# A change to a kernel

A Trainium2 kernel in Tile. Each change is traced through the code before it is run; then its result is given, and at the end why.

## The inputs

From the reference program:

~~~python
D_MODEL = 1024
BATCH = 1
SEQ = 512
DEPTH = 1
HEAD_DIM = D_MODEL // 16
RET_HEADS = 8
NSA_HEADS = 8
NSA_KV_GROUPS = 2
HEADS_PER_GROUP = NSA_HEADS // NSA_KV_GROUPS
RET_WIDTH = RET_HEADS * HEAD_DIM
NSA_WIDTH = NSA_HEADS * HEAD_DIM
MIX_WIDTH = RET_WIDTH + NSA_WIDTH
KV_WIDTH = NSA_KV_GROUPS * HEAD_DIM
RET_CHUNK = 128
RET_ROPE_BASE = 10000.0
NSA_ROPE_BASE = 500000.0
ROPE_DIM = HEAD_DIM // 4
CMP_BLOCK = 32
CMP_STRIDE = 16
CMP_HIDDEN = 256
SLC_BLOCK = 64
SLC_TOPK = 16
WINDOW = 512
NSA_QBLK = 64
NEG = -1e30
BIG = 1e9
EPS = 1e-6
SPLITS = (RET_WIDTH, RET_WIDTH, RET_WIDTH, RET_WIDTH, NSA_WIDTH, 6 * KV_WIDTH, 3 * NSA_HEADS, NSA_WIDTH)
PROJ_WIDTH = sum(SPLITS)
CHUNK = 64
HEAD_DIM_2 = 64
H_SB = 8
H_CH = 8
W_SB = H_SB * HEAD_DIM_2
W_CH = H_CH * HEAD_DIM_2
MIX_WIDTH_2 = W_SB + W_CH
LOOKBACK = 8
BAND = (LOOKBACK + 1) * CHUNK
REL_CLIP = 128
Q_BLOCK = 128
D_FF = 2816
PLE_DIM = 256
NEG_INF = -1e30
_drawn_inputs = setup_inputs
def setup_inputs(seed=0):
    out = dict(first_inputs(seed))
    for name, value in second_inputs(seed + 1).items():
        if name != "x":
            out[name + "_2"] = value
    return out
def setup_inputs(seed=0):
    import zlib
    import numpy as np
    out = dict(_drawn_inputs(seed))
    spreads = {}
    factors = {'g_post': 2.729,
     'cmp_pe_k': 8.0,
     'cmp_w1_k': 2.773,
     'cmp_w2_k': 2.838,
     'cmp_pe_v': 4.865,
     'rel_bias_2': 8.0,
     'g_ffn2_pre_2': 2.855,
     'g_ffn2_post_2': 4.161}
    for name, (base, spread) in spreads.items():
        noise = np.random.default_rng([zlib.crc32(name.encode()), seed]).standard_normal(out[name].shape)
        drawn = base * np.exp(spread * noise) if base else spread * noise
        out[name] = __import__('jax').numpy.asarray(drawn.astype(out[name].dtype))
    for name, factor in factors.items():
        out[name] = (out[name] * factor).astype(out[name].dtype)
    return out
~~~

## The kernel

This version passes the check below. Parts that the changes do not touch are left out, as marked.

~~~python
import math
from contextlib import ExitStack
import numpy as np
import concourse.bass as bass
import concourse.tile as tile
from concourse import mybir
from concourse.bass_utils import run_bass_kernel_spmd as _run
F32 = mybir.dt.float32
F32R = mybir.dt.float32r
I32 = mybir.dt.int32
AF = mybir.ActivationFunctionType
ALU = mybir.AluOpType
AX = mybir.AxisListType
PSUM = bass.MemoryType.PSUM
P = 128
SEQ = 512
D = 1024
NT = SEQ // P
HD = 64
D_FF = 2816
# ... lines 21 to 29 stand in the diff
    if a.shape[1] < 1024:
        a = np.concatenate([a, np.zeros((P, 1024 - a.shape[1]), np.float32)], axis=1)
    return a
def _nsa_perm():
    return np.concatenate([np.arange(h * HD, (h + 1) * HD) for p in range(4) for h in (p, p + 4)])
def weight_items():
    items = []
    def tm(name, src, cols, nks, rows=None):
        k0 = 0
        for i, nk in enumerate(nks):
            def f(inp, k0=k0, nk=nk):
                w = inp[src][0]
                if rows is not None:
                    w = w[rows]
                return _tm(w, cols, k0, nk)
            items.append(((name, i), f))
            k0 += nk
    r = np.arange
    two = [2] * 4
    perm = _nsa_perm()
    for part in (1, 0):
        for h in range(2):
            c0 = part * D + h * 512
# ... lines 53 to 62 stand in the diff
                w = inp[s][0][i * 512:(i + 1) * 512]
                return w.reshape(4, P, 256).transpose(1, 0, 2).reshape(P, 1024)
            items.append((("w1" + which, i), f))
    def f2(inp):
        a = np.stack([inp["cmp_w2_" + s][0].reshape(2, P, HD) for s in "kv"])
# ... lines 68 to 73 stand in the diff
    for i in range(4):
        tm(("rg", i), "w_in", r(1536 + i * P, 1536 + (i + 1) * P), [8])
    for i in range(4):
        tm(("ng", i), "w_in", 3352 + perm[i * P:(i + 1) * P], [8])
    out_rows = np.concatenate([np.arange(512), 512 + perm])
# ... lines 79 to 109 left out
def const_tables():
    a = np.zeros((P, C1_W), np.float32)
# ... lines 112 to 118 stand in the diff
    gq = np.exp(t[:, None] * lg[None, :]) * HD ** -0.5
    gk = np.exp(-t[:, None] * lg[None, :])
    a[:, 896:928] = gq.reshape(NT, P, 8).transpose(1, 0, 2).reshape(P, 32)
# ... lines 122 to 128 stand in the diff
    a[:, 1128] = (i >= 31)
    a[:, 1129] = -0.5
    b = np.zeros((P, C2_W), np.float32)
# ... lines 132 to 138 stand in the diff
    f = lambda s: np.asarray(inp[s])
    host = {k: np.asarray(v) for k, v in inp.items()}
    out = {"wpack": np.stack([fn(host) for _, fn in ITEMS])}
    out["x"] = f("x")[0]
    out["ct"] = np.ascontiguousarray(f("c")[0].reshape(8, P).T)
# ... lines 144 to 155 left out
    rb = f("rel_bias_2")[0]
# ... lines 157 to 164 left out
class Prog:
    def __init__(self, ctx, nc, tc, a, out, dbg=None, stop=None):
        self.nc, self.tc, self.a, self.out = nc, tc, a, out
# ... lines 168 to 174 stand in the diff
        self.split_at = 0
        self.get_at = 0
        self.raw = {}
        self.hl = {}
        self.RA, self.SA = 6, 2
    def name(self, s):
        self.n += 1
        return f"{s}_{self.n}"
    def U(self, shape, dt=F32, s="u"):
        return self.sb.tile(shape, dt, name=self.name(s), tag="u", bufs=N_UNITS)
    def S(self, shape, dt=F32, s="s"):
        return self.sb.tile(shape, dt, name=self.name(s), tag="s", bufs=N_SMALL)
    def T(self, shape, dt=F32, s="t", bufs=12):
        return self.sb.tile(shape, dt, name=self.name(s), tag="t", bufs=bufs)
# ... lines 189 to 196 stand in the diff
            self.nc.sync.dma_start(t, self.a["wpack"][self.dma_at])
            self.raw[self.dma_at] = t
            self.dma_at += 1
# ... lines 200 to 221 left out
    def mm3(self, out, ah, al, bh, bl, start, stop):
        mm = self.nc.tensor.matmul
        mm(out, ah, bh, start=start, stop=False)
        mm(out, ah, bl, start=False, stop=False)
        mm(out, al, bh, start=False, stop=stop)
    def tm_group(self, name, nks, lhs, banks, ncols=512, tail=0, done=None):
        toks = list(range(len(banks)))
        nk_all = sum(nks)
        k = 0
        def one(it, kk, kg, t):
            h, l = it
            ah, al = lhs(kg, t)
            c = slice(kk * ncols, (kk + 1) * ncols)
            self.mm3(banks[t][:, :ncols], ah, al, h[:, c], l[:, c], kg == 0, kg == nk_all - 1)
        n = len(nks)
        for i in range(n - tail):
            it = self.get((name, i))
            for kk in range(nks[i]):
                for t in toks:
                    one(it, kk, k + kk, t)
                    yield
            k += nks[i]
        if tail:
            its = [self.get((name, i)) for i in range(n - tail, n)]
            for t in toks:
                kg = k
                for it, nk in zip(its, nks[n - tail:]):
                    for kk in range(nk):
                        one(it, kk, kg, t)
                        kg += 1
                        yield
                if done:
                    done(t)
        elif done:
            for t in toks:
                done(t)
    def fm_tile(self, name, xh, xl, bank, c0=0, c1=512, it=None):
# ... lines 259 to 261 left out
        mm = self.nc.tensor.matmul
# ... lines 263 to 269 left out
    def bank_transpose(self, src, xh, xl, t):
        nc = self.nc
        for q in range(2):
            b = self.B("tp")
            for j in range(4):
                k = 4 * q + j
                nc.tensor.transpose(b[:, j * P:(j + 1) * P], src[:, k * P:(k + 1) * P], self.ident)
            for u in range(2):
                hv = xh[2 * q + u][:, :, t * P:(t + 1) * P]
                lv = xl[2 * q + u][:, :, t * P:(t + 1) * P]
                bv = b[:, u * 256:(u + 1) * 256].rearrange("p (k c) -> p k c", k=2)
                nc.scalar.activation(hv, bv, AF.Copy)
                nc.vector.tensor_tensor(lv, bv, hv.bitcast(F32), op=ALU.subtract)
    def new_x(self):
        return ([self.U([P, 2, 512], F32R, "xh") for _ in range(4)], [self.U([P, 2, 512], F32R, "xl") for _ in range(4)])
    def row(self, s, off=0):
        t = self.U([P, 1024], F32, "row")
        src = self.a[s]
        self.nc.gpsimd.dma_start(t, bass.AP(tensor=src.tensor, offset=src.offset + off, ap=[[0, P], [1, 1024]]))
        return t
    def rstd(self, ss, n, eps=EPS):
        r = self.T([P, 1])
        self.nc.gpsimd.tensor_scalar(r, ss, 1.0 / n, eps, op0=ALU.mult, op1=ALU.add)
        r2 = self.T([P, 1])
        self.nc.gpsimd.tensor_tensor(r2, r, self.nh, op=ALU.pow)
        return r2
# ... lines 296 to 300 left out
        b.ss = self.T([P, NT, 4], F32, "ss")
        b.fg, b.x, b.xn, b.r = {}, {}, {}, {}
        b.xh = b.xl = None
        return b
    def post_half(self, b, t, h, bank, gate=None):
# ... lines 306 to 309 left out
        junk = self.S([P, 512], F32, "junk")
        nc.scalar.activation(junk, src, AF.Square, accum_out=b.ss[:, t, h:h + 1])
        nc.vector.tensor_tensor(b.fg[t][:, h * 512:(h + 1) * 512], src, b.grow[:, h * 512:(h + 1) * 512], op=ALU.mult)
    def post_stage(self, b, t, stage):
# ... lines 314 to 318 left out
        elif stage == 2:
# ... lines 320 to 328 left out
            junk = b.fg[t]
# ... lines 330 to 350 left out
    def load_x(self, b):
        for t in range(NT):
            b.x[t] = self.U([P, 1024], F32, "xres")
            self.nc.gpsimd.dma_start(b.x[t], b.xsrc(t))
# ... lines 355 to 362 left out
        for _ in group(done):
# ... lines 364 to 370 left out
def run_all(g):
    for _ in g:
        pass
def weave(main, fill, ratio=1.0):
    acc = 0.0
    for n in main:
        acc += ratio * (1 if n is None else n)
        while acc >= 1.0:
            acc -= 1.0
            next(fill, None)
def chain(*gs):
    for g in gs:
        yield from g
def bview(ap, shape):
    return ap.to_broadcast(shape)
class Part1(Prog):
    def load_consts(self):
# ... lines 388 to 395 stand in the diff
        o = C1[key] - P
        return self.k1[:, o:o + w]
    def rope_tables(self):
        nc = self.nc
        pi = self.C([P, 5], I32, "pos")
# ... lines 401 to 444 left out
    def modulation(self, part, cb, epilogue):
        for h in range(2):
            b = self.B("ada")
            yield from self.tm_group(("ada", part, h), [2] * 4, lambda k, t: (self.ch[:, k, :], self.cl[:, k, :]), [b])
            epilogue(h, b)
# ... lines 450 to 462 stand in the diff
        self.ch = self.U([P, 8, P], F32R, "ch")
        self.cl = self.U([P, 8, P], F32R, "cl")
# ... lines 465 to 499 stand in the diff
            hv = dh[u][:, :, t * P:(t + 1) * P]
            lv = dl[u][:, :, t * P:(t + 1) * P]
            bv = b[:, u * 256:(u + 1) * 256].rearrange("p (k c) -> p k c", k=2)
            nc.scalar.activation(hv, bv, AF.Copy)
            nc.vector.tensor_tensor(lv, bv, hv.bitcast(F32), op=ALU.subtract)
    def rot_ret(self, bank, dec, t):
        nc = self.nc
        qs = self.S([P, 8, 2, 32], F32, "qs")
# ... lines 508 to 512 left out
        cs, sn = self.cosd[:, t], self.sind[:, t]
# ... lines 514 to 521 left out
    def rot16(self, qs, n, t, rows=P):
# ... lines 523 to 525 left out
        cs = self.cos16[:rows, t].rearrange("p a c -> p (a c)")
# ... lines 527 to 532 left out
    def two(self, s):
        return [self.U([P, 2, 512], F32R, s) for _ in range(2)]
    def proj_ret(self):
        nc = self.nc
        self.qh, self.ql, self.kh, self.kl = (self.two(s) for s in ("qh", "ql", "kh", "kl"))
        self.rv = [self.U([P, 8, 128], F32R, "rv") for _ in range(NT)]
        decq, deck = self.k1s("decq", 32), self.k1s("deck", 32)
        def rot(banks, dec, dh, dl):
            for t in range(NT):
                r = self.rot_ret(banks[t], dec, t)
                yield
                self.tr4(r, dh, dl, t)
                yield
        def vout(banks):
            for t in range(NT):
# ... lines 548 to 550 left out
                nc.vector.tensor_scalar(m, m, 1.0 / 64, None, op0=ALU.mult)
                vs = self.S([P, 8, 64], F32, "vs")
                nc.vector.tensor_tensor(vs, v3, m[:, :, None].to_broadcast([P, 8, 64]), op=ALU.subtract)
                nc.scalar.activation(self.rv[t][:, :, 0:64], vs, AF.Copy)
                nc.vector.tensor_tensor(self.rv[t][:, :, 64:128], vs, self.rv[t][:, :, 0:64].bitcast(F32), op=ALU.subtract)
# ... lines 556 to 567 stand in the diff
        self.nqh, self.nql = self.two("nqh"), self.two("nql")
        b = [self.B("nq") for _ in range(NT)]
        yield from self.tm_group("nq", [2] * 4, self.lhs_x, b)
# ... lines 571 to 577 stand in the diff
            nq_out(t)
            yield
        self.kTh = self.U([P, 2, 512], F32R, "kTh")
        self.kTl = self.U([P, 2, 512], F32R, "kTl")
        self.vsw = [self.U([P, 2, 2, 2, 128], F32R, "vsw") for _ in range(2)]
        b = [self.B("kvsw") for _ in range(NT)]
        yield from self.tm_group("kvsw", [2] * 4, self.lhs_x, b)
        for t in range(NT):
            v = b[t].rearrange("p (s kv c) -> p s kv c", s=2, kv=2)
            ks = self.S([P, 4, 64], F32, "ks")
            nc.scalar.activation(ks.rearrange("p (s g) c -> p s (g c)", s=2), v[:, :, 0, :], AF.Copy)
            vv = v[:, :, 1, :].rearrange("p s (g c) -> p s g c", g=2)
            vh = self.vsw[t // 2][:, t % 2, :, :, 0:64]
            nc.scalar.activation(vh, vv, AF.Copy)
            nc.vector.tensor_tensor(self.vsw[t // 2][:, t % 2, :, :, 64:128], vv, vh.bitcast(F32), op=ALU.subtract)
# ... lines 593 to 598 stand in the diff
        self.gl = self.C([P, NT, 24], F32, "gl")
        for t in range(NT):
# ... lines 601 to 607 stand in the diff
                for par in range(2):
                    src = tp[g * 64:(g + 1) * 64, 0:256].rearrange("p (kv m two) -> p kv m two", kv=2, two=2)[:, :, :, par]
                    dst = self.K2[par * 64:(par + 1) * 64, :, g, t * 64:(t + 1) * 64]
                    if par == 0:
                        nc.scalar.activation(dst, src, AF.Copy)
# ... lines 613 to 615 left out
    def compress(self):
# ... lines 617 to 620 left out
        for kv in range(2):
# ... lines 622 to 628 left out
            for u in range(2):
                v = Ff[:, u * 8:(u + 1) * 8].rearrange("p m g n -> p m (g n)")
                nc.scalar.activation(fs[u][:, :, 0, :], v, AF.Copy)
                nc.vector.tensor_tensor(fs[u][:, :, 1, :], v, fs[u][:, :, 0, :].bitcast(F32), op=ALU.subtract)
            FS.append(fs)
# ... lines 634 to 640 stand in the diff
                    m = i * 4 + m4
# ... lines 642 to 649 left out
            tmp = self.S([P, 256], F32, "hf")
            hs = self.S([P, 256], F32, "hs")
# ... lines 652 to 663 stand in the diff
            hid.append((hh, hl))
            yield
# ... lines 666 to 672 stand in the diff
                c = slice(kv * 128 + j * 64, kv * 128 + (j + 1) * 64)
                sel = (lambda z: z[:, j].rearrange("p r n -> p (r n)")[:, 0:M])
                self.mm3(b[0:M, 0:64], sel(hh), sel(hl), wh[:, c], wl[:, c], j == 0, j == 1)
            outs.append(b)
# ... lines 677 to 683 stand in the diff
        nc.gpsimd.memset(self.bdh.bitcast(F32), 0.0)
        nc.gpsimd.memset(self.bdl.bitcast(F32), 0.0)
        for g in range(2):
            r, c = slice(g * 64, g * 64 + 64), slice(g * 32, g * 32 + 32)
            nc.scalar.activation(self.bdh[r, c], tp[0:64, c], AF.Copy)
# ... lines 689 to 693 left out
    def blocks(self, pt):
        H, L, Z = pt
        yield 0, H[:, 0:512], L[:, 0:512]
        yield 1, H[:, 512:896], L[:, 512:896]
# ... lines 698 to 704 stand in the diff
        h, l = {"X": (H[:, 0:512], L[:, 0:512]), "Y": (H[:, 512:1024], L[:, 512:1024]), "Z": (Z[:, 0, :], Z[:, 1, :])}[piece]
        nc.scalar.activation(h, src, AF.Copy)
        nc.vector.tensor_tensor(l, src, h.bitcast(F32), op=ALU.subtract)
    def av(self, bank, pt, v, start, stop):
        for jb, h, l in self.blocks(pt):
# ... lines 710 to 718 left out
    def qk_t(self, bank, c0, jb, qh, ql, kh, kl, rows, first=True):
# ... lines 720 to 722 left out
        mm = self.nc.tensor.matmul
        skip = not first
        mm(o, kh[rows, kc], qh[rows, q], start=first, stop=False, skip_group_check=skip)
        mm(o, kh[rows, kc], ql[rows, q], start=False, stop=False, skip_group_check=skip)
# ... lines 727 to 733 stand in the diff
            if len(srcs) > 1:
                if i == 0:
                    acc = sq
                else:
                    nc.vector.tensor_tensor(acc, acc, sq, op=ALU.add)
# ... lines 739 to 744 left out
        nc.vector.tensor_scalar(vf, b[:, 0:NT * n], 1.0 / count, eps, op0=ALU.mult, op1=ALU.add)
# ... lines 746 to 752 stand in the diff
                                   v.rearrange("p t n -> p (t n)")[:, :, None].to_broadcast([P, NT * n, w]))
# ... lines 754 to 756 left out
    def retention(self):
# ... lines 758 to 760 left out
        self.o_ret = [self.U([P, 2, 512], F32, "oret") for _ in range(2)]
        pts = {}
        banks = {}
        def scores(h, piece):
# ... lines 765 to 771 stand in the diff
                d = b.rearrange("p (a c) -> p a c", a=4)[:, 0:4:3, :]
                nc.vector.tensor_tensor(d, d, rmask[:, None, :].to_broadcast([P, 2, P]), op=ALU.mult)
                self.pt_split(pts[h], "Y", b)
            else:
                jb = 0 if piece == "X" else 2
                self.qk_t(b, 0, jb, qh, ql, kh, kl, r)
# ... lines 778 to 784 stand in the diff
        rs = {}
        def norm_a(p):
            rs[p] = self.feature_rstd([self.o_ret[p // 2][:, p % 2]], ones64[:, 0:P:64], 2, HD, 1e-5)
# ... lines 788 to 811 left out
    def sm_scores(self, st, it, qh, ql, kh, kl, rows, add):
# ... lines 813 to 819 stand in the diff
        mm(b[:, :n], ql[rows, q], kh[rows, 0:n], start=False, stop=True)
        pr = self.S([P, 512], F32, "pr")
        m = st["m"]
        i0, i1 = b[:, :n], add(it)
        o = pr[:, :n]
        if len(i1.shape) == 3:
# ... lines 826 to 834 stand in the diff
        m, pr, n = st["m"], st["p"][it], (it + 1) * P
        nc.vector.reciprocal(m[:, it, 3:4], m[:, it, 2:3])
        if gate is None:
            nc.vector.tensor_scalar(pr[:, :n], pr[:, :n], m[:, it, 3:4], None, op0=ALU.mult)
        else:
            nc.vector.tensor_scalar(pr[:, :n], pr[:, :n], m[:, it, 3:4], gate(it), op0=ALU.mult, op1=ALU.mult)
    def sm_trans(self, st, piece):
# ... lines 842 to 848 stand in the diff
            bl = [(1, 1), (1, 2), (1, 3), (3, 3)]
        else:
            bl = [(2, 2), (2, 3)]
        for n, (jb, it) in enumerate(bl):
# ... lines 853 to 875 left out
    def cmp_attention(self):
        nc = self.nc
        e = self.S([P, NT * 24], F32, "ge")
        glf = self.gl.rearrange("p t c -> p (t c)")
        nc.scalar.activation(e, glf, AF.Exp, scale=-1.0)
        nc.vector.tensor_scalar(e, e, 1.0, None, op0=ALU.add)
        nc.vector.reciprocal(glf, e)
# ... lines 883 to 891 stand in the diff
                         self.bdh, self.bdl, True, True)
            s = self.S([P, 8, 32], F32, "cs")
            cm = self.k1s("cmask", 128)[:, t * 32:(t + 1) * 32]
# ... lines 895 to 903 stand in the diff
            gv = gates[:, t, :, 0].rearrange("p (g q) -> p q g", g=2)
            nc.vector.tensor_tensor(mv, mv, gv, op=ALU.mult)
            if t == 0:
                nc.vector.tensor_scalar(m[:, :, 2], m[:, :, 2], vis, None, op0=ALU.mult)
            nc.vector.tensor_tensor(s, s, m[:, :, 2:3].to_broadcast([P, 8, 32]), op=ALU.mult)
            sf = s.rearrange("p h n -> p (h n)")
            for u in range(2):
                nc.tensor.transpose(tps[u][:, t * P:(t + 1) * P], sf[:, u * P:(u + 1) * P], self.ident)
            yield
        self.pch = self.U([P, 2, 512], F32R, "pch")
        self.pcl = self.U([P, 2, 512], F32R, "pcl")
        for u in range(2):
            nc.scalar.activation(self.pch[:, u], tps[u], AF.Copy)
            nc.vector.tensor_tensor(self.pcl[:, u], tps[u], self.pch[:, u].bitcast(F32), op=ALU.subtract)
        yield
    def nsa(self):
        nc = self.nc
        self.o_nsa = [self.U([P, 2, 512], F32, "onsa") for _ in range(2)]
        cm = self.k1s("cm", 512)
        banks = {}
        units = []
        for p in range(4):
            for g in range(2):
                rows = slice(g * 64, g * 64 + 64)
# ... lines 928 to 934 stand in the diff
                            nc.tensor.matmul(b, self.vcr[r, :], src[r, p // 2, :], start=i == 0, stop=False)
                    def finish(st, p=p, g=g, s=s):
                        b = banks[p, g]
                        self.av(b, st["pt"], lambda jb: self.vsw[jb // 2][:, jb % 2, s, g, :], False, s == 1)
                        if s == 1:
                            self.fixup(b, self.o_nsa[p // 2][:, p % 2], g)
                    u = dict(qk=(self.nqh[p // 2][:, p % 2], self.nql[p // 2][:, p % 2], self.kTh[:, s], self.kTl[:, s]),
                             rows=rows, add=lambda it: cm[:, 512 - (it + 1) * P:512],
                             gate=lambda it, head=head, s=s: self.gates[:, it, head, 1 + s:2 + s], finish=finish)
                    if s == 0:
                        u["begin"] = begin
                    units.append(u)
        yield from self.sm_pipeline(units)
# ... lines 948 to 956 left out
        it = self.get((("rg", i), 0) if i < 4 else (("ng", i - 4), 0))
        yield from self.fm_tile(None, self.xh, self.xl, b, it=it)
# ... lines 959 to 969 left out
        self.xh, self.xl = self.new_x()
# ... lines 971 to 978 left out
    def out_proj(self, name, n, grow, xsrc, nxt, tail=3, lhs=None):
        b = self.post_begin(grow, xsrc, nxt)
        self.load_x(b)
        banks = [self.B("o0") for _ in range(NT)]
# ... lines 983 to 989 stand in the diff
    def part1(self):
        self.xs = [self.dr.tile([P, 1024], F32, name=f"xs{t}") for t in range(NT)]
        self.startup()
# ... lines 993 to 1007 stand in the diff
# ... lines 1008 to 1010 left out
        grow2 = self.row("g_ffn1_pre_2")
        self.out_proj("wo", 4, self.gpost, lambda t: self.a["x"][t * P:(t + 1) * P, :], dict(save=True, grow=grow2))
class Part2(Part1):
# ... lines 1014 to 1059 left out
    def qk2(self, nm, scale, dh, dl, half_n=False):
        nc = self.nc
        def out(i, b):
            h, l = dh[i // 2][:, i % 2], dl[i // 2][:, i % 2]
            nc.scalar.activation(h, b, AF.Copy, scale=scale)
            nc.vector.scalar_tensor_tensor(l, b, scale, h.bitcast(F32), op0=ALU.mult, op1=ALU.subtract)
        if half_n:
            its = [self.get(((nm, i), 0)) for i in range(4)]
            bs = [self.B(nm) for _ in range(4)]
            for c0 in (0, 256):
                for it, b in zip(its, bs):
                    yield from self.fm_tile(None, self.xh, self.xl, b, c0, c0 + 256, it=it)
            for i in range(4):
                out(i, bs[i])
        else:
            for i in range(4):
                it = self.get(((nm, i), 0))
                b = self.B(nm)
                yield from self.fm_tile(None, self.xh, self.xl, b, it=it)
                out(i, b)
# ... lines 1080 to 1087 left out
    def stick(self):
        nc = self.nc
        mm = nc.tensor.matmul
# ... lines 1091 to 1094 left out
        def zs(h):
            p, r = h // 2, slice(64 * (h % 2), 64 * (h % 2) + 64)
            qh, ql = self.qah[p // 2][:, p % 2], self.qal[p // 2][:, p % 2]
            kh, kl = self.kah[p // 2][:, p % 2], self.kal[p // 2][:, p % 2]
            s = st[h] = {"b": {}, "sp": {}}
            T = self.U([P, 1024], F32, "st")
            TZ = self.S([P, 256], F32, "stz")
            s["t"] = {"X": T[:, 0:512], "Y": T[:, 512:1024], "Z": TZ}
            H, L, Z = self.new_pt()
# ... lines 1104 to 1110 stand in the diff
                    mm(b[:, c0:c0 + P], idr, sneg, start=False, stop=True, skip_group_check=True)
                w = 256 if piece == "Z" else 512
                t = s["t"][piece]
# ... lines 1114 to 1124 left out
        def acc(h):
            s = st[h]
            s["pt"] = self.new_pt()
            for piece in "YZX":
# ... lines 1129 to 1138 left out
                w = 256 if piece == "Z" else 512
                t = s["t"][piece]
                nc.scalar.activation(t, b[:, :w], AF.Exp)
                self.pt_split(s["pt"], piece, t)
# ... lines 1143 to 1149 stand in the diff
        for h in range(9):
            gs = []
            if h < 8:
                gs.append(zs(h))
# ... lines 1154 to 1162 left out
    def band(self):
        nc = self.nc
        self.o_b = [self.U([P, 2, 512], F32, "ob") for _ in range(2)]
        rbf = self.C([P, 8], F32, "rbf")
        nc.gpsimd.dma_start(rbf, self.a["rbf"])
        rb = [self.U([P, 4, 256], F32, "rb") for _ in range(2)]
        bm = self.k2[:, 384:512]
# ... lines 1170 to 1172 left out
        for h in range(8):
            p, rows = h // 2, slice(64 * (h % 2), 64 * (h % 2) + 64)
            bias = {}
# ... lines 1176 to 1187 stand in the diff
                                  self.kbh[p // 2][:, p % 2], self.kbl[p // 2][:, p % 2]),
                              rows=rows, add=lambda it, bias=bias: bias["t"][:, 512 - (it + 1) * P:512],
                              gate=None, begin=begin, finish=finish))
        yield from self.sm_pipeline(units)
# ... lines 1192 to 1201 left out
    def ple(self):
        nc = self.nc
        pt = self.U([P, 2, 512], F32, "pt")
# ... lines 1205 to 1221 left out
        banks = [self.B("pg") for _ in range(NT)]
# ... lines 1223 to 1225 left out
        banks1 = [self.B("pg") for _ in range(NT)]
# ... lines 1227 to 1231 left out
    def part2(self):
# ... lines 1233 to 1238 left out
        run_all(self.qk2("qa", HD ** -0.5, self.qah, self.qal, half_n=True))
        run_all(self.qk2("ka", 1.0, self.kah, self.kal))
        self.va = [self.U([P, 8, 128], F32R, "va") for _ in range(NT)]
        run_all(self.v2("va", self.va))
# ... lines 1243 to 1255 stand in the diff
        gc = self.C([P, 8], F32, "gc")
        nc.gpsimd.dma_start(gc, self.a["gout"])
        mh, ml = self.new_x()
# ... lines 1259 to 1261 left out
        self.xh, self.xl = mh, ml
        if self.stop == "mixed2":
            return
        grow = self.row("g_mix_post_2")
        self.out_proj("wo2", 4, grow, lambda t: self.xs[t], dict(save=True, grow=self.row("g_ffn2_pre_2")))
        self.ffn(2, dict(save=True, grow=None))
        self.ple()
# ... lines 1269 to 1275 stand in the diff
            p.part2()
        if dump:
            dump(p)
def kernel(**inputs):
# ... lines 1280 to 1282 left out
    for name, v in layout(inputs).items():
# ... lines 1284 to 1290 stand in the diff
~~~

## The check

Each version is built for the chip and then run in the instruction-level simulator with its race detector on. The run must end, and the outputs must be finite and agree with the reference within bounds. A version can fail by a data race, a semaphore race, a deadlock, NaN or inf, wrong values, a read of memory that it has not written, or a refusal by the build. The simulator fills memory that was never written with NaN and refuses most reads of bytes that still belong to an earlier tile. Tile gives a tile its slot at its first write; tiles of one tag take their slots in the order in which the code first writes them, while other ready work may be reordered; a deadlock over slots is found when the kernel is built. The race detector takes semaphore waits and drains, with what follows from them, as order. Queue order serves between TensorE's matmuls and transposes, except in the row-tile case below; on another engine it does not order a compute instruction's write after an earlier compute instruction's read, whatever the distance. It also counts as data races, when nothing orders them, two engines on one PSUM bank and 32-partition quadrant, reads included; two matmuls from different row tiles of one tiling mode into one bank and quadrant; and two Pool instructions in which different Q7 cores both read or both write the same 16 partitions, the cores being counted from each operand's start partition. A wait on an engine's compute instruction covers its earlier compute instructions. Most reads of SBUF or PSUM bytes last written under another tensor's name are refused, padding included.

## Change 1, to the kernel above

~~~diff
--- before.py
+++ after.py
@@ -21,9 +21,12 @@
 NF = D_FF // P
 NC_CMP = 31
 NEG = -1e30
+BIG = 1e30
 EPS = 1e-6
-N_UNITS = 46
+N_UNITS = 39
 N_SMALL = 8
+N_PT = 6
+W_RET, W_CMP, W_NSA, W_STICK = 3.0, 6.0, 0.8, 1.5
 def _tm(w, cols, k0, nk):
     a = w[k0 * P:(k0 + nk) * P, cols]
     a = a.reshape(nk, P, a.shape[1]).transpose(1, 0, 2).reshape(P, -1)
@@ -53,10 +56,8 @@
             tm(("ada", part, h), "w_ada", r(c0, c0 + 512), two)
     tm("rq", "w_in", r(0, 512), two)
     tm("rk", "w_in", r(512, 1024), two)
+    tm("kvg", "w_in", np.concatenate([r(2560, 2816), r(3328, 3352)]), [3, 3, 2])
     tm("rv", "w_in", r(1024, 1536), two)
-    tm("nq", "w_in", 2048 + perm, two)
-    tm("kvsw", "w_in", r(2560 + 256, 2560 + 768), two)
-    tm("kvg", "w_in", np.concatenate([r(2560, 2816), r(3328, 3352)]), [3, 3, 2])
     for which in ("k", "v"):
         for i in range(4):
             def f(inp, i=i, s="cmp_w1_" + which):
@@ -68,6 +69,8 @@
         a = a.transpose(2, 0, 1, 3).reshape(P, 256)
         return np.concatenate([a, np.zeros((P, 768), np.float32)], axis=1)
     items.append((("w2", 0), f2))
+    tm("nq", "w_in", 2048 + perm, two)
+    tm("kvsw", "w_in", r(2560 + 256, 2560 + 768), two)
     for h in range(2):
         c0 = 2 * D + h * 512
         tm(("ada", 2, h), "w_ada", r(c0, c0 + 512), two)
@@ -112,7 +115,7 @@
     i = np.arange(P)
     a[:, 0:128] = np.eye(P)
     a[:, 128:256] = (i[:, None] <= i[None, :])
-    a[:, 256 + 384:768] = np.where(i[None, :] <= i[:, None], 0.0, NEG)
+    a[:, 256 + 384:768] = np.where(i[None, :] <= i[:, None], 0.0, BIG)
     a[:, 768:896] = (i[:, None] // 64 == i[None, :] // 64)
     lg = np.log1p(-np.power(2.0, -5.0 - np.arange(8)))
     t = np.arange(SEQ)
@@ -122,7 +125,7 @@
     a[:, 928:960] = gk.reshape(NT, P, 8).transpose(1, 0, 2).reshape(P, 32)
     n = np.arange(32)
     ok = (16 * n[None, :] + 31 <= t[:, None]) & (n[None, :] < NC_CMP)
-    a[:, 960:1088] = np.where(ok, 0.0, NEG).reshape(NT, P, 32).transpose(1, 0, 2).reshape(P, 128)
+    a[:, 960:1088] = np.where(ok, 0.0, BIG).reshape(NT, P, 32).transpose(1, 0, 2).reshape(P, 128)
     f = np.float32
     a[:, 1088:1120] = np.power(f(10000.0), -(np.arange(32, dtype=f) / f(32)))[None]
     a[:, 1120:1128] = np.power(f(500000.0), -(np.arange(8, dtype=f) / f(8)))[None]
@@ -132,7 +135,7 @@
     b[:, 0:128] = np.where(i[:, None] < i[None, :], 0.0, NEG)
     b[:, 128:256] = np.where(i[:, None] >= i[None, :], -1.0, 0.0)
     b[:, 256:384] = -1.0
-    b[:, 384:512] = np.where((i[:, None] // 64 >= i[None, :] // 64), 0.0, NEG)
+    b[:, 384:512] = np.where((i[:, None] // 64 >= i[None, :] // 64), 0.0, BIG)
     b[:, 512:640] = 1.0
     return a, b
 def layout(inp):
@@ -168,7 +171,7 @@
         self.dbg = dbg or {}
         self.stop = stop
         self.sb = ctx.enter_context(tc.tile_pool(name="sb", bufs=1))
-        self.ps = ctx.enter_context(tc.tile_pool(name="ps", bufs=8, space=PSUM))
+        self.ps = ctx.enter_context(tc.tile_pool(name="ps", bufs=4, space=PSUM))
         self.dr = ctx.enter_context(tc.tile_pool(name="dr", bufs=1, space=bass.MemoryType.DRAM))
         self.n = 0
         self.dma_at = 0
@@ -189,8 +192,8 @@
     def C(self, shape, dt=F32, s="c"):
         n = self.name(s)
         return self.sb.tile(shape, dt, name=n, tag=n, bufs=1)
-    def B(self, s="b"):
-        return self.ps.tile([P, 512], F32, name=self.name(s), tag="ps")
+    def B(self, s="b", tag="mm"):
+        return self.ps.tile([P, 512], F32, name=self.name(s), tag=tag)
     def dma_to(self, i):
         while self.dma_at < min(i, len(ITEMS)):
             t = self.U([P, 1024], F32, "raw")
@@ -388,8 +391,6 @@
         nc, a = self.nc, self.a
         self.ident = self.C([P, P], F32, "ident")
         nc.scalar.dma_start(self.ident, a["k1"][:, 0:P])
-        self.nh = self.C([P, 1], F32, "nh")
-        nc.gpsimd.memset(self.nh, -0.5)
         self.k1 = self.U([P, 1008], F32, "k1")
         nc.scalar.dma_start(self.k1, a["k1"][:, P:C1_W])
     def k1s(self, key, w):
@@ -450,13 +451,8 @@
     def startup(self):
         nc, a = self.nc, self.a
         ct = self.C([P, 8], F32, "ct")
-        nc.scalar.dma_start(ct, a["ct"])
-        self.load_consts()
-        xt = []
-        for t in range(NT):
-            xt.append(self.U([P, 1024], F32, "x0"))
-            nc.scalar.dma_start(xt[t], a["x"][t * P:(t + 1) * P, :])
-        b_sc, gp, b_sh = self.row("b_ada", 1024), self.row("g_pre"), self.row("b_ada", 0)
+        nc.sync.dma_start(ct, a["ct"])
+        self.dma_to(8)
         cs = self.C([P, 8], F32, "cs")
         nc.scalar.preload_act_table_set("silu_and_others")
         nc.scalar.activation(cs, ct, AF.Silu)
@@ -465,35 +461,44 @@
         cbc = cs[:, :, None].to_broadcast([P, 8, P])
         nc.scalar.activation(self.ch, cbc, AF.Copy)
         nc.vector.tensor_tensor(self.cl, cbc, self.ch.bitcast(F32), op=ALU.subtract)
+        b_sc, gp = self.row("b_ada", 1024), self.row("g_pre")
         ss = self.T([P, NT])
-        r = []
-        self.dma_to(4)
-        for t in range(NT):
-            junk = self.U([P, 1024], F32, "junk")
-            nc.scalar.activation(junk, xt[t], AF.Square, accum_out=ss[:, t:t + 1])
-            r.append(self.rstd(ss[:, t:t + 1], D))
-        self.rope_tables()
+        r, xt = [], []
+        self.nh = self.C([P, 1], F32, "nh")
+        nc.gpsimd.memset(self.nh, -0.5)
+        def load_x():
+            for t in range(NT):
+                xt.append(self.U([P, 1024], F32, "x0"))
+                nc.sync.dma_start(xt[t], a["x"][t * P:(t + 1) * P, :])
+                junk = self.U([P, 1024], F32, "junk")
+                nc.scalar.activation(junk, xt[t], AF.Square, accum_out=ss[:, t:t + 1])
+                r.append(self.rstd(ss[:, t:t + 1], D))
         def ep_scale(h, bank):
             c = slice(h * 512, (h + 1) * 512)
             nc.vector.tensor_tensor(b_sc[:, c], bank, b_sc[:, c], op=ALU.add)
             nc.vector.scalar_tensor_tensor(gp[:, c], b_sc[:, c], 1.0, gp[:, c], op0=ALU.add, op1=ALU.mult)
+            if h == 0:
+                load_x()
             for t in range(NT):
                 nc.vector.scalar_tensor_tensor(xt[t][:, c], xt[t][:, c], r[t], gp[:, c], op0=ALU.mult, op1=ALU.mult)
+        run_all(self.modulation(1, None, ep_scale))
+        b_sh = self.row("b_ada", 0)
+        self.load_consts()
+        self.rope_tables()
+        self.xh, self.xl = self.new_x()
         def ep_shift(h, bank):
             c = slice(h * 512, (h + 1) * 512)
             nc.vector.tensor_tensor(b_sh[:, c], bank, b_sh[:, c], op=ALU.add)
-        run_all(self.modulation(1, None, ep_scale))
+            for t in range(NT):
+                nc.vector.tensor_tensor(xt[t][:, c], xt[t][:, c], b_sh[:, c], op=ALU.add)
+                self.tr4(xt[t][:, c], self.xh[2 * h:2 * h + 2], self.xl[2 * h:2 * h + 2], t)
         run_all(self.modulation(0, None, ep_shift))
-        self.xh, self.xl = self.new_x()
-        for t in range(NT):
-            nc.vector.tensor_tensor(xt[t], xt[t], b_sh, op=ALU.add)
-            self.bank_transpose(xt[t], self.xh, self.xl, t)
     def lhs_x(self, k, t):
         c = slice(t * P, (t + 1) * P)
         return self.xh[k // 2][:, k % 2, c], self.xl[k // 2][:, k % 2, c]
     def tr4(self, src, dh, dl, t, n=4):
         nc = self.nc
-        b = self.B("tp")
+        b = self.B("tp", "at")
         for j in range(n):
             nc.tensor.transpose(b[:, j * P:(j + 1) * P], src[:, j * P:(j + 1) * P], self.ident)
         for u in range(n // 2):
@@ -556,12 +561,13 @@
                 yield
         bq = [self.B("rq") for _ in range(NT)]
         run_all(self.tm_group("rq", [2] * 4, self.lhs_x, bq, tail=3))
-        bk = [self.B("rk") for _ in range(NT)]
+        bk = [self.B("rk", "at") for _ in range(NT)]
         weave(rot(bq, decq, self.qh, self.ql), g := self.tm_group("rk", [2] * 4, self.lhs_x, bk), 4.0)
         run_all(g)
+        weave(rot(bk, deck, self.kh, self.kl), g := self.proj_kvg(), 3.0)
+        run_all(g)
         bv = [self.B("rv") for _ in range(NT)]
-        weave(rot(bk, deck, self.kh, self.kl), g := self.tm_group("rv", [2] * 4, self.lhs_x, bv), 4.0)
-        run_all(g)
+        run_all(self.tm_group("rv", [2] * 4, self.lhs_x, bv))
         run_all(vout(bv))
     def proj_nsa(self):
         nc = self.nc
@@ -571,7 +577,7 @@
         b2 = []
         def nq_out(t):
             qs = self.S([P, 8, 64], F32, "nqs")
-            nc.scalar.activation(qs, b[t].rearrange("p (h c) -> p h c", h=8), AF.Copy, scale=HD ** -0.5)
+            nc.scalar.activation(qs, b[t].rearrange("p (h c) -> p h c", h=8), AF.Copy, scale=-HD ** -0.5)
             self.rot16(qs, 8, t)
             self.tr4(qs.rearrange("p h c -> p (h c)"), self.nqh, self.nql, t)
         for t in range(NT):
@@ -593,6 +599,8 @@
             self.rot16(ks, 4, t)
             self.tr4(ks.rearrange("p h c -> p (h c)"), [self.kTh], [self.kTl], t, n=2)
             yield
+    def proj_kvg(self):
+        nc = self.nc
         b = [self.B("kvg") for _ in range(NT)]
         yield from self.tm_group("kvg", [3, 3, 2], self.lhs_x, b, ncols=280)
         self.K2 = self.U([P, 2, 2, 256], F32, "K2")
@@ -601,7 +609,7 @@
             ks = self.S([P, 256], F32, "kcs")
             nc.scalar.activation(ks, b[t][:, 0:256], AF.Copy)
             nc.vector.tensor_copy(self.gl[:, t, :], b[t][:, 256:280])
-            tp = self.B("tp")
+            tp = self.B("tp", "at")
             for j in range(2):
                 nc.tensor.transpose(tp[:, j * P:(j + 1) * P], ks[:, j * P:(j + 1) * P], self.ident)
             for g in range(2):
@@ -634,7 +642,7 @@
             yield
         hid = []
         for kv, nm in enumerate("kv"):
-            b = self.B("hid")
+            b = self.B("hid", "at")
             for i in range(4):
                 h, l = self.get(("w1" + nm, i))
                 for m4 in range(4):
@@ -652,12 +660,12 @@
             nc.scalar.activation(tmp[0:64, :], b[64:128, 0:256], AF.Copy)
             nc.vector.tensor_tensor(hs[0:64, :], b[0:64, 0:256], tmp[0:64, :], op=ALU.add)
             nc.scalar.activation(hs[0:64, :], hs[0:64, :], AF.Silu)
-            tp = self.B("tp")
+            tp = self.B("tp", "at")
             for j in range(2):
                 nc.tensor.transpose(tp[:, j * 64:(j + 1) * 64], hs[0:64, j * P:(j + 1) * P], self.ident[0:64, 0:64])
             tv = tp[:, 0:128].rearrange("p (j n) -> p j n", j=2)
-            hh = self.S([P, 2, 2, 64], F32R, "hh")
-            hl = self.S([P, 2, 2, 64], F32R, "hl")
+            hb = self.S([P, 2, 2, 2, 64], F32R, "hb")
+            hh, hl = hb[:, 0], hb[:, 1]
             for r in range(2):
                 nc.scalar.activation(hh[:, :, r, :], tv, AF.Copy)
                 nc.vector.tensor_tensor(hl[:, :, r, :], tv, hh[:, :, r, :].bitcast(F32), op=ALU.subtract)
@@ -666,7 +674,7 @@
         wh, wl = self.get(("w2", 0))
         outs = []
         for kv in range(2):
-            b = self.B("w2")
+            b = self.B("w2", "at")
             hh, hl = hid[kv]
             M = 64 if kv == 0 else 128
             for j in range(2):
@@ -677,7 +685,7 @@
         kcs = self.S([P, 1, 64], F32, "kcs")
         nc.scalar.activation(kcs[0:64, 0, :], outs[0][0:64, 0:64], AF.Copy)
         self.rot16(kcs[0:64], 1, 4, rows=64)
-        tp = self.B("tp")
+        tp = self.B("tp", "at")
         nc.tensor.transpose(tp[0:64, 0:64], kcs[0:64, 0, :], self.ident[0:64, 0:64])
         self.bdh = self.C([P, 64], F32R, "bdh")
         self.bdl = self.C([P, 64], F32R, "bdl")
@@ -698,7 +706,8 @@
         yield 2, Z[:, 0, :], Z[:, 1, :]
         yield 3, H[:, 896:1024], L[:, 896:1024]
     def new_pt(self):
-        return (self.U([P, 1024], F32R, "pth"), self.U([P, 1024], F32R, "ptl"), self.S([P, 2, 256], F32R, "ptz"))
+        h, l = (self.sb.tile([P, 1024], F32R, name=self.name("pt"), tag="pt", bufs=N_PT) for _ in range(2))
+        return h, l, self.sb.tile([P, 2, 256], F32R, name=self.name("pz"), tag="pz", bufs=N_PT // 2)
     def pt_split(self, pt, piece, src):
         nc = self.nc
         H, L, Z = pt
@@ -727,7 +736,7 @@
         mm(o, kl[rows, kc], qh[rows, q], start=False, stop=True, skip_group_check=skip)
     def feature_rstd(self, srcs, sel, n, count, eps):
         nc = self.nc
-        b = self.B("var")
+        b = self.B("var", "at")
         for i, o in enumerate(srcs):
             sq = self.S([P, 512], F32, "sq")
             nc.scalar.activation(sq, o, AF.Square)
@@ -746,7 +755,7 @@
         nc.gpsimd.tensor_tensor(vf, vf, self.nh.to_broadcast([P, NT * n]), op=ALU.pow)
         return v
     def spread(self, v, n):
-        b = self.B("sp")
+        b = self.B("sp", "at")
         w = P // n
         rep = self.S([P, 512], F32, "rep")
         self.nc.vector.tensor_copy(rep.rearrange("p (a w) -> p a w", w=w),
@@ -765,7 +774,7 @@
             p, r = h // 2, slice(64 * (h % 2), 64 * (h % 2) + 64)
             qh, ql = self.qh[p // 2][:, p % 2], self.ql[p // 2][:, p % 2]
             kh, kl = self.kh[p // 2][:, p % 2], self.kl[p // 2][:, p % 2]
-            b = self.B("rs")
+            b = self.B("rs", "at")
             if piece == "Y":
                 self.qk_t(b, 0, 1, qh, ql, kh, kl, r)
                 self.qk_t(b, 384, 3, qh, ql, kh, kl, r)
@@ -778,7 +787,7 @@
                 nc.vector.tensor_tensor(b[:, 0:P], b[:, 0:P], rmask, op=ALU.mult)
                 self.pt_split(pts[h], piece, b[:, 0:512 - jb * P])
         def out(h):
-            banks[h] = self.B("ro")
+            banks[h] = self.B("ro", "at")
             self.av(banks[h], pts.pop(h), lambda jb: self.rv[jb][:, h, :], True, True)
             o = self.o_ret[h // 4][:, (h // 2) % 2]
             self.fixup(banks.pop(h), o, h % 2)
@@ -813,7 +822,7 @@
         nc = self.nc
         n = (it + 1) * P
         q = slice(it * P, (it + 1) * P)
-        b = self.B("sc")
+        b = self.B("sc", "at")
         mm = nc.tensor.matmul
         mm(b[:, :n], qh[rows, q], kh[rows, 0:n], start=True, stop=False)
         mm(b[:, :n], qh[rows, q], kl[rows, 0:n], start=False, stop=False)
@@ -826,9 +835,8 @@
             a = i1.shape[1]
             i0 = i0.rearrange("p (a c) -> p a c", a=a)
             o = o.rearrange("p (a c) -> p a c", a=a)
-        nc.vector.tensor_tensor_reduce(o, i0, i1, 1.0, NEG, op0=ALU.add, op1=ALU.max, accum_out=m[:, it, 0:1])
-        nc.vector.tensor_scalar(m[:, it, 1:2], m[:, it, 0:1], -1.0, None, op0=ALU.mult)
-        nc.scalar.activation(pr[:, :n], pr[:, :n], AF.Exp, bias=m[:, it, 1:2], accum_out=m[:, it, 2:3])
+        nc.vector.tensor_tensor_reduce(o, i0, i1, 1.0, BIG, op0=ALU.add, op1=ALU.min, accum_out=m[:, it, 0:1])
+        nc.scalar.activation(pr[:, :n], pr[:, :n], AF.Exp, bias=m[:, it, 0:1], scale=-1.0, accum_out=m[:, it, 2:3])
         st["p"][it] = pr
     def sm_scale(self, st, it, gate):
         nc = self.nc
@@ -842,7 +850,7 @@
         nc = self.nc
         if "pt" not in st:
             st["pt"] = self.new_pt()
-        b = self.B("tp")
+        b = self.B("tp", "at")
         if piece == "X":
             bl = [(0, it) for it in range(4)]
         elif piece == "Y":
@@ -883,9 +891,9 @@
         gates = self.gl.rearrange("p t (h b) -> p t h b", b=3)
         self.gates = gates
         vis = self.k1s("vis", 1)
-        tps = [self.B("ct") for _ in range(2)]
+        tps = [self.B("ct", "at") for _ in range(2)]
         for t in range(NT):
-            b = self.B("cs")
+            b = self.B("cs", "at")
             for p in range(4):
                 q = slice(t * P, (t + 1) * P)
                 self.mm3(b[:, p * 64:(p + 1) * 64], self.nqh[p // 2][:, p % 2, q], self.nql[p // 2][:, p % 2, q],
@@ -895,9 +903,9 @@
             nc.vector.tensor_tensor(s, b[:, 0:256].rearrange("p (h n) -> p h n", h=8),
                                     cm[:, None, :].to_broadcast([P, 8, 32]), op=ALU.add)
             m = self.T([P, 8, 3], F32, "cm")
-            nc.vector.tensor_reduce(m[:, :, 0], s, axis=AX.X, op=ALU.max)
+            nc.vector.tensor_reduce(m[:, :, 0], s, axis=AX.X, op=ALU.min)
             nc.vector.tensor_tensor(s, s, m[:, :, 0:1].to_broadcast([P, 8, 32]), op=ALU.subtract)
-            nc.scalar.activation(s, s, AF.Exp)
+            nc.scalar.activation(s, s, AF.Exp, scale=-1.0)
             nc.vector.tensor_reduce(m[:, :, 1], s, axis=AX.X, op=ALU.add)
             nc.vector.reciprocal(m[:, :, 2], m[:, :, 1])
             mv = m[:, :, 2].rearrange("p (q g) -> p q g", g=2)
@@ -928,7 +936,7 @@
                 head = p + 4 * g
                 for s in range(2):
                     def begin(p=p, g=g):
-                        b = banks[p, g] = self.B("no")
+                        b = banks[p, g] = self.B("no", "at")
                         rr = (p % 2) * 64 + g * 32
                         r = slice(rr, rr + 32)
                         for i, src in enumerate((self.pch, self.pcl)):
@@ -983,7 +991,7 @@
         run_all(self.tm_group((name, 0), [2] * n, lhs or self.lhs_x, banks))
         for t in range(NT):
             self.post_half(b, t, 0, banks[t])
-        banks1 = [self.B("o1") for _ in range(NT)]
+        banks1 = [self.B("o1", "at") for _ in range(NT)]
         xh, xl = self.boundary(b, lambda done: self.tm_group((name, 1), [2] * n, lhs or self.lhs_x, banks1, tail=tail,
                                                              done=lambda t: done(t, banks1[t])))
         self.xh, self.xl = xh, xl
@@ -993,15 +1001,14 @@
         if self.stop == "startup":
             return
         self.proj_ret()
-        f = self.proj_nsa()
-        weave(self.retention(), f, 3.0)
+        f = chain(self.compress(), self.proj_nsa())
+        weave(self.retention(), f, W_RET)
         run_all(f)
         if self.stop == "ret":
             return
-        run_all(self.compress())
         f = self.proj_gates()
-        weave(self.cmp_attention(), f, 6.0)
-        weave(self.nsa(), f, 0.8)
+        weave(self.cmp_attention(), f, W_CMP)
+        weave(self.nsa(), f, W_NSA)
         run_all(f)
         if self.stop == "nsa":
             return
@@ -1104,7 +1111,7 @@
             s["sph"] = {"X": H[:, 0:512], "Y": H[:, 512:1024], "Z": Z[:, 0, :]}
             s["spl"] = {"X": L[:, 0:512], "Y": L[:, 512:1024], "Z": Z[:, 1, :]}
             for piece in "YZX":
-                b = s["b"][piece] = self.B("z")
+                b = s["b"][piece] = self.B("z", "at")
                 for jb in ((1, 3) if piece == "Y" else ((2,) if piece == "Z" else (0,))):
                     c0 = pos[jb][1]
                     self.qk_t(b, c0, jb, qh, ql, kh, kl, r, first=c0 == 0)
@@ -1143,7 +1150,7 @@
                 yield
         def out(h):
             s = st.pop(h)
-            b = self.B("ao")
+            b = self.B("ao", "at")
             self.av(b, s["pt"], lambda jb: self.va[jb][:, h, :], True, True)
             self.fixup(b, self.o_a[h // 4][:, (h // 2) % 2], h % 2)
             yield
@@ -1176,12 +1183,12 @@
             def begin(h=h, bias=bias):
                 bt = self.S([P, 512], F32, "bias")
                 nc.gpsimd.memset(bt[:, 0:256], 0.0)
-                nc.vector.tensor_scalar(bt[:, 256:384], rb[h // 4][:, h % 4, 0:128], rbf[:, h:h + 1], None, op0=ALU.subtract)
-                nc.vector.scalar_tensor_tensor(bt[:, 384:512], rb[h // 4][:, h % 4, 128:256], rbf[:, h:h + 1], bm,
-                                               op0=ALU.subtract, op1=ALU.add)
+                nc.vector.tensor_scalar(bt[:, 256:512], rb[h // 4][:, h % 4, :], rbf[:, h:h + 1], -1.0,
+                                        op0=ALU.subtract, op1=ALU.mult)
+                nc.gpsimd.tensor_tensor(bt[:, 384:512], bt[:, 384:512], bm, op=ALU.add)
                 bias["t"] = bt
             def finish(st, h=h):
-                b = self.B("bo")
+                b = self.B("bo", "at")
                 self.av(b, st["pt"], lambda jb: self.vb[jb][:, h, :], True, True)
                 self.fixup(b, self.o_b[h // 4][:, (h // 2) % 2], h % 2)
             units.append(dict(qk=(self.qbh[p // 2][:, p % 2], self.qbl[p // 2][:, p % 2],
@@ -1243,13 +1250,13 @@
         nc.scalar.preload_act_table_set("natural_log_exp_and_others")
         def fill():
             self.qbh, self.qbl = self.two("qbh"), self.two("qbl")
-            yield from self.qk2("qb", HD ** -0.5, self.qbh, self.qbl)
+            yield from self.qk2("qb", -HD ** -0.5, self.qbh, self.qbl)
             self.kbh, self.kbl = self.two("kbh"), self.two("kbl")
             yield from self.qk2("kb", 1.0, self.kbh, self.kbl)
             self.vb = [self.U([P, 8, 128], F32R, "vb") for _ in range(NT)]
             yield from self.v2("vb", self.vb)
         f = fill()
-        weave(self.stick(), f, 1.5)
+        weave(self.stick(), f, W_STICK)
         run_all(f)
         if self.stop == "stick":
             return
@@ -1269,7 +1276,6 @@
         assert self.get_at == len(ITEMS)
 def program(nc, tc, a, out, stop=None, dump=None):
     with ExitStack() as ctx:
-        ctx.enter_context(tc.manual_schedule())
         p = Part2(ctx, nc, tc, a, out, stop=stop)
         p.part1()
         if stop not in ("startup", "ret", "nsa", "mixed1", "wo"):
@@ -1284,7 +1290,7 @@
         arrays[f"in_{name}_dram"] = v
         a[name] = nc.dram_tensor(f"in_{name}_dram", v.shape, mybir.dt.from_np(v.dtype), kind="ExternalInput").ap()
     out = nc.dram_tensor("out_0_dram", (SEQ, D), F32, kind="ExternalOutput").ap()
-    with tile.TileContext(nc) as tc:
+    with tile.TileContext(nc, schedule_with_timeline_sim=True) as tc:
         program(nc, tc, a, out)
     r = _run(nc, [arrays], core_ids=[0])
     return r.results[0]["out_0_dram"].reshape(1, SEQ, D)
~~~

### Trace

**Step 1. The hunks in order.**
- Constants: `BIG = 1e30`, `N_UNITS` 46→39, `N_PT = 6`; the weave ratios get names and keep their values.
- `weight_items`: `kvg` moves before `rv`; `nq` and `kvsw` move after `w2`.
- `const_tables`: `cm`, `cmask` and the band mask change from NEG to BIG.
- The PSUM pool goes from `bufs=8` to `bufs=4`; `B` gets a tag, default "mm".
- `nh` moves into `startup`. There `dma_to(8)` comes first, x loads inside `ep_scale`, constants load later, and `tr4` runs per half in `ep_shift`.
- `tr4`: bank tag "at".
- `proj_ret`: `bk` on "at"; `rot(bk)` is woven with `proj_kvg`; `rv` runs alone.
- `nq_out`: negative scale; `proj_kvg` is split off, its `tp` on "at".
- `compress`: banks on "at"; `hh` and `hl` become halves of `hb`.
- `new_pt`: tags "pt" (6 slots) and "pz" (3).
- `feature_rstd`, `spread`, `retention`, `sm_scores`, `sm_trans`, `cmp_attention`, `nsa`, `o1`, `stick`, `band`: banks on "at"; the softmaxes use min and `scale=-1.0`.
- `part1`: `compress` is chained before `proj_nsa` under `retention`.
- `band`: negated bias, mask added on gpsimd; `qb` scale negated.
- `manual_schedule` is removed; `schedule_with_timeline_sim=True` is added.

**Step 2. PSUM space.** Two tags × 4 slots × one 2 KiB bank give 8 banks. The Trainium skill, "PSUM — Partial Sum Buffer", gives 8 banks per partition. The total fits, but each tag now cycles through four banks instead of a shared eight.

**Step 3. Weight order.** The list now reads ada 1, ada 0, rq, rk, kvg, rv, w1k, w1v, w2, nq, kvsw, ada 2. The calls run `rq`, `rk`, `proj_kvg`, `rv`, `compress` (w1k, w1v, w2), `proj_nsa` (nq, kvsw). The sequences agree.

**Step 4. `startup`.** `nh` is set by the memset before `load_x` calls `rstd`. `ident` is loaded by `load_consts` before `ep_shift` calls `tr4`. For h = 1, `tr4(xt[t][:, 512:1024], xh[2:4], xl[2:4], t)` writes chunks k = 4..7 into `xh[2]`, `xh[3]`, matching `xh[k // 2][:, k % 2]` in `lhs_x`. Each "tp" bank is written and emptied inside one `tr4`, with the ada bank on "mm". No bank slot is held across another bank request here.

**Step 5. First weave: "at" slots by hand.** The line is `weave(rot(bq, ...), g := tm_group("rk", ..., bk), 4.0)` with `bk` four "at" tiles. `weave` takes one main step, then four fill steps. `tm_group` has 4 items × 2 kk × 4 t = 32 yields, and `rot` has 8 yields: 8 × 4.0 = 32.
- Main step 1: `rot_ret(bq[0])` reads an "mm" bank. Fill steps 1–4: `one(it, 0, 0, t)` for t = 0..3 with `kg == 0`. These are the first writes of `bk[0]`, `bk[1]`, `bk[2]`, `bk[3]`, so all four "at" slots are taken.
- Main step 2: `self.tr4(r, self.qh, self.ql, 0)` runs `b = self.B("tp", "at")` and transposes into it. Call this tile tq0; it is the fifth "at" tile in write order and needs one `bk` released.
- Main steps 4, 6, 8: tq1, tq2, tq3 are sixth, seventh and eighth. The `rk` matmuls reach kg = 7 after main step 8.

**Step 6. Can reordering free the slots?** `bk[t]` is released after its last reader, `rot_ret(banks[t], deck, t)` in the second weave. In program order that comes after tq0..tq3, so an in-order TensorE queue would stop at tq0. Other ready work may be reordered, so the `rk` matmuls can pass the tq0 transposes: `bk` are already first written. The question moves to whether `rot_ret(bk[0])` can run while tq0 is blocked.

**Step 7. The "s" slots that `rot_ret` needs.** `rot_ret` opens with `qs = self.S([P, 8, 2, 32], F32, "qs")`, tag "s", `N_SMALL = 8`. Its other allocations lie in lines left out. The returned `r` of each q trip stays live until its `tr4` reads it.
- Tiles of "s" are first written in code order: all tiles of q trips 0..3, then the `qs` of k trip 0.
- With tq0..tq3 blocked, the four q results are held. If they are "s" tiles, four of eight slots remain for temporaries, which free themselves within `rot_ret`.
- So `rot_ret(bk[0])` can get a slot provided one trip needs at most four at once beyond those held, and `bk[0]` is then released to tq0. The printed lines show no certain cycle at tq0.

**Step 8. The second weave.** The "at" order continues tk0, tk1, tk2, tk3, then the `proj_kvg` `tp` tiles. `proj_kvg` has 8 × 4 = 32 matmul yields and this weave supplies 8 × 3.0 = 24, so its `tp` tiles come last. With q results held, `rot_ret(bk[0])` frees a bank, tq0 runs and frees both its bank and one `r`; tq1..tq3 follow through that one bank, then tk0. The `kvg` banks need `bq` released, which `rot_ret(bq[t])` does without any "at" slot. The chain resolves only if the scheduler hoists `rot_ret(bk[0])` and the later `rk` matmuls into `bk[0]` over the blocked tq0; since `manual_schedule` is removed and ready work may be reordered, that hoist is available.

**Step 9. `retention` with `compress`.** "hid" holds one "at" slot through its accumulation, and `outs` holds two until read. "rs", "ro", "var" and "sp" are each written and drained in one step. At most two long-lived tiles stand against four slots. `nq` and `kvsw` take four "mm" banks in turn, each read by `nq_out` or the `ks` loop, whose `tr4` uses "at".

**Step 10. `cmp_attention` and `nsa`.** `tps` holds two "at" slots over t = 0..3; "cs" cycles through the other two. In `nsa`, `banks[p, g]` lives from `begin` (s = 0) to `finish` (s = 1); the pipeline depth is in lines left out. Its competitors "sc" and "tp" are drained without needing "no". `proj_gates` lines are left out.

**Step 11. `out_proj` and `stick`.** `banks1` takes four "at" slots, while `bank_transpose` uses `self.B("tp")` on "mm", freed by `post_half`; no cycle. In `stick`, `zs(h)` writes three "z" banks on "at" and calls `new_pt`; `acc` calls it again. If `acc` keeps accumulating into `s["b"]`, three banks of head h−1 are live while `zs(h)` asks for three more; `acc(h−1)` releases them without an "at" tile. Three pt sets match `zs(h)`, the split of h−1 and the output of h−1; `out` releases the last. The interleave is in lines left out.

**Step 12. Signs.** With q negated, the score is −s + BIG on masked entries; m is the minimum, −max s; `Exp(-1·x + m)` equals exp(s − max s), and masked entries give 0. In `cmp_attention`, exp(−(x − min)) is the same; fully masked rows give exp(0) and are zeroed by `vis`. The band bias is −(rb − rbf) plus BIG. The Trainium skill, "ScalarE: Activation LUTs", gives `func(scale * in + bias)`, which matches. The gpsimd add touches SBUF only, all operands from partition 0, and depends on the vector write of columns 256:512.

**Step 13. SBUF.** Before: 46 × 4 KiB = 184 KiB. After: 39 × 4 + 6 × 4 + 3 × 2 = 186 KiB. `hb` is 512 × 4 B = 2 KiB, the existing "s" size. Growth is 2 KiB; the full total cannot be formed from the printed lines.

**Step 14. Weighing.** No value, race or unwritten-read fault was found. The riskiest new access is the tq0 transpose into a fifth "at" tile while `bk` holds all four. It is closed by the removal of `ctx.enter_context(tc.manual_schedule())`, which lets `rot_ret(banks[t], dec, t)` on `bk[0]` run first. A slot deadlock remains possible through the tighter "u" and "at" counts, but none follows from the printed lines. The forecast is a pass, with a deadlock at build as the main alternative.

Verdict before the run: it passes the check (chance of passing: 52 in 100).

### Result

The version deadlocked.

~~~text
DeadlockException: Deadlock detected!
Tile tp_154_651 (needed by I-652, InstMatmult from kernel.py::503) is waiting for a slot of tag 'at' of pool 'ps' (bufs=4); all of that tag's slots are held by rk_144_621, rk_145_622, rk_146_623, rk_147_624.
If the tiles on a line above must be live at the same time, raise bufs= for their tag or give some of them another tag.
  line 1293, in kernel: with tile.TileContext(nc, schedule_with_timeline_sim=True) as tc:
~~~

## Trying a fix

The message has `tp_154_651`, needed by I-652, waiting for an "at" slot (bufs=4) while `rk_144_621` to `rk_147_624` hold all four. Step 5 counted this: four `rk` fill steps take the slots before the first `tr4` of `rot(bq, ...)`. The escape in steps 6 to 8 fails. That `tr4` makes the first write of `self.qh`, tag "u"; weight tiles that `self.get` makes for later `rk` items likely have the same tag, so they queue behind it and `bk` never finishes. The line that set it off is `b = self.B("tp", "at")` in `tr4`. The q transposes need a bank outside "at": `rot_ret(banks[t], dec, t)` has just released an "mm" one. The k transposes must stay on "at", since `kvg` fills "mm" there. No other printed `tr4` call has this clash.

~~~diff
--- before.py
+++ after.py
@@ -497,7 +497,7 @@
         c = slice(t * P, (t + 1) * P)
         return self.xh[k // 2][:, k % 2, c], self.xl[k // 2][:, k % 2, c]
-    def tr4(self, src, dh, dl, t, n=4):
-        nc = self.nc
-        b = self.B("tp", "at")
+    def tr4(self, src, dh, dl, t, n=4, tag="at"):
+        nc = self.nc
+        b = self.B("tp", tag)
         for j in range(n):
             nc.tensor.transpose(b[:, j * P:(j + 1) * P], src[:, j * P:(j + 1) * P], self.ident)
@@ -543,9 +543,9 @@
         self.rv = [self.U([P, 8, 128], F32R, "rv") for _ in range(NT)]
         decq, deck = self.k1s("decq", 32), self.k1s("deck", 32)
-        def rot(banks, dec, dh, dl):
+        def rot(banks, dec, dh, dl, tag):
             for t in range(NT):
                 r = self.rot_ret(banks[t], dec, t)
                 yield
-                self.tr4(r, dh, dl, t)
+                self.tr4(r, dh, dl, t, tag=tag)
                 yield
         def vout(banks):
@@ -563,7 +563,7 @@
         run_all(self.tm_group("rq", [2] * 4, self.lhs_x, bq, tail=3))
         bk = [self.B("rk", "at") for _ in range(NT)]
-        weave(rot(bq, decq, self.qh, self.ql), g := self.tm_group("rk", [2] * 4, self.lhs_x, bk), 4.0)
+        weave(rot(bq, decq, self.qh, self.ql, "mm"), g := self.tm_group("rk", [2] * 4, self.lhs_x, bk), 4.0)
         run_all(g)
-        weave(rot(bk, deck, self.kh, self.kl), g := self.proj_kvg(), 3.0)
+        weave(rot(bk, deck, self.kh, self.kl, "at"), g := self.proj_kvg(), 3.0)
         run_all(g)
         bv = [self.B("rv") for _ in range(NT)]
~~~

Each transpose now follows the release of a bank of its own tag: `bq[t]` on "mm", then `bk[t]` on "at". Program order alone resolves both weaves, and `kvg` begins after the q transposes. The eight banks and SBUF sizes are unchanged. The main risk is a later deadlock that this one hid: `stick` may hold three "z" banks per head against four slots, and the 39 "u" slots or left-out "mm" users may be too tight. A pass is somewhat likelier than not. Chance of passing: 60 in 100.

The patched version passed the check.

The run confirms that moving the q transposes to "mm" removes the deadlock; the patched version was not run on a chip. The raw weight tiles are printed on tag "u"; that the tiles `h, l` which `self.get` returns share it was a guess at left-out lines, which no run tested. The message names only the bank slots, so what kept the later `rk` matmuls or `rot_ret` on `bk[0]` from passing the blocked `tr4` stays inferred. "must stay on "at"" is not proven: no run put the k transposes on "mm". The patch cures the fault and keeps the tag split. With it the `kvg` banks can wait for slots that the q transposes hold.

## Why change 1 failed

The deciding rule is that a slot frees only after its tile's last access (for a `bk` bank, its last reader), and Tile makes the first writes of one tag in code order. A `bk` bank could free only after fill step 29 at the earliest and its `rot_ret`.

In the original kernel all banks shared eight slots. `bq` and `bk` filled them, and `rot_ret` on `bq[0]` freed one before `tr4` asked.

On a chip. The build stops while the instructions are being ordered, so no program exists and nothing reaches a chip.

The trace in hindsight. Step 5 found the right tile, and the counts 32, 24 and 186 KiB recount correctly.

Step 6 had no proof for "the `rk` matmuls can pass the tq0 transposes". It checked the output banks but not the weight operands `h, l`. Step 7 tested only tag "s" and closed with "no certain cycle at tq0"; Step 8 then declared "that hoist is available", which the deadlock disproves. Both assumed that everything upstream of `rot_ret` on `bk[0]` was independent of the blocked `tr4`.

No step visited the "u" order, so the hoist stayed unproven. Step 14 was false to call the clash closed by the removal of `manual_schedule`. Its main alternative, a deadlock at build, is what came. The patched version passed with the rest of the change in place.

To carry over. When a pool's slots are split into tags, check wherever work is interleaved for a tile requested while all slots of its tag are held by tiles whose last reader comes later in the code. Do not count on reordering to free them until every tile upstream of that reader, in every tag, is shown to be first written independently of the blocked tile.
